# A change to a kernel

A Trainium2 kernel in raw Bass. Each change is traced through the code before it is run; then its result is given, and at the end why.

## The inputs

From the reference program:

~~~python
D_MODEL = 1024
BATCH = 1
SEQ = 256
DEPTH = 1
CHUNK = 64
EPS = 1e-6
GLA_HEADS = 4
GLA_DK = 128
GLA_DV = 128
GLA_LOWRANK = 16
GLA_TAU = 16.0
GLA_QK = GLA_HEADS * GLA_DK
GLA_V = GLA_HEADS * GLA_DV
SGU_GROUPS = 4
SGU_GROUP_DIM = 128
SGU_BLOCK = 128
SGU_W = SGU_GROUPS * SGU_GROUP_DIM
PEER_HEADS = 8
PEER_DKEY = 256
PEER_NKEYS = 128
PEER_TOPK = 16
PEER_EXPERTS = PEER_NKEYS * PEER_NKEYS
PEER_TOKEN_BLOCK = 128
IN_COLS = (GLA_QK, GLA_QK, GLA_V, GLA_V, GLA_LOWRANK, SGU_W, SGU_W, D_MODEL, D_MODEL)
IN_WIDTH = sum(IN_COLS)
ATTN_HEADS = 8
ATTN_QK_DIM = 32
ATTN_V_DIM = 2 * ATTN_QK_DIM
ATTN_WIDTH = ATTN_HEADS * ATTN_V_DIM
Q_BLOCK = 128
SSM_HEADS = 16
SSM_HEAD_DIM = 64
SSM_WIDTH = SSM_HEADS * SSM_HEAD_DIM
SSM_GROUPS = 2
SSM_HEADS_PER_GROUP = SSM_HEADS // SSM_GROUPS
SSM_STATE = 128
CONV_WIDTH = 4
CHUNK_2 = 128
MIX_WIDTH = ATTN_WIDTH + SSM_WIDTH
D_FF = 2816
Q_COLS = ATTN_HEADS * 2 * ATTN_QK_DIM
K_COLS = ATTN_HEADS * 2 * ATTN_QK_DIM
def setup_inputs(seed=0):
    out = dict(first_inputs(seed))
    for name, value in second_inputs(seed + 1).items():
        if name != "x":
            out[name + "_2"] = value
    return out
def setup_inputs(seed=0):
    import zlib
    import numpy as np
    out = dict(_drawn_inputs(seed))
    spreads = {}
    factors = {'gla_norm_g': 7.925,
     'sgu_ln_g': 11.824,
     'sgu_ln_b': 11.82,
     'sgu_b': 8.311,
     'lambda_q1_2': 8.0,
     'lambda_k1_2': 6.248,
     'lambda_k2_2': 45.925,
     'attn_subln_g_2': 3.068,
     'conv_b_2': 3.429,
     'ffn2_post_g_2': 3.571,
     'norm2_g': 2.829}
    for name, (base, spread) in spreads.items():
        noise = np.random.default_rng([zlib.crc32(name.encode()), seed]).standard_normal(out[name].shape)
        drawn = base * np.exp(spread * noise) if base else spread * noise
        out[name] = __import__('jax').numpy.asarray(drawn.astype(out[name].dtype))
    for name, factor in factors.items():
        out[name] = (out[name] * factor).astype(out[name].dtype)
    return out
~~~

## The kernel

This version passes the check below. Parts that the changes do not touch are left out, as marked.

~~~python
import math
from contextlib import ExitStack
import concourse.bass as bass
from concourse import mybir
P = 128
T, D = 256, 1024
NT, NK = T // P, D // P
RING = 3
PART = 1024
ITEM = 2 * PART
NBUF = 3
EPS = 1e-6
# ... lines 13 to 15 left out
SPARSE = 96
# ... lines 17 to 31 left out
SSM_H, SSM_G, SSM_P = 16, 2, 64
XC = 12
CONVW = 4
# ... lines 35 to 49 left out
S_MIX = S_FFA + 3 * NF
S_XB, S_AQ, S_AK, S_AV, S_ZZ = (S_MIX + 4 * n for n in (0, 3, 4, 5, 6))
# ... lines 52 to 64 left out
def _part(main=None, other=None):
    global _parts, _counted
    if main is None and other is None:
# ... lines 68 to 132 left out
_use(("cum", "act"), *[(f"ss{i}", "act") for i in range(4)], ("cb", "dve"))
_by_feature("ak0", "ak1", "dve", "dve")
_use(*[(f"ss{i}", "act") for i in range(4, 8)])
for _r in range(4):
    _use(*[(f"at{i}", "dve") for i in range(4 * _r, 4 * _r + 4)])
# ... lines 138 to 151 left out
MAIN_AT = {name: i for i, (name, _) in enumerate(MAIN)}
# ... lines 153 to 179 left out
for _name, _k in TSTAGES:
    for _j in range(_k):
        _i = T_AT[_name] + _j
        if _name in FOUR_BANKS:
            T_BANK.append((6, 7, 4, 5)[(_j + 2 * (_name == "yb")) % 4])
        elif _name == "ffa":
            T_BANK.append(_j)
        elif _name == "ext":
            T_BANK.append((4, 5, 0, 1)[_j])
        else:
            T_BANK.append(SSM_BANKS[_j] if _name == "ssm" else 6 + _i % 2)
STREAMS = {"n1": (0, "norm1"), "ya": (0, "gla"), "yb": (4, None), "mg": (0, None), "n2": (0, "norm2"),
           "ffa": (0, "ffa"), "mix": (0, "mix"), "att": (0, "subln"), "ssm": (0, "ssm"), "ffb": (0, "ffb")}
STREAM_AT, _n = {}, 0
for _name, _k in TSTAGES:
    if _name in STREAMS:
        STREAM_AT[_name] = _n
        _n += _k
def reader_of(stage, j):
    return {"pt": 1, "ext": 0}.get(stage, (T_AT[stage] + j) % 2)
def reads_upto(i, who):
    return sum(1 for _, e in MAIN[:i + 1] if e == who)
def program(nc, x, panels1, experts, peer_u, peer_v, ffa, panels2, ffb, cols, conv_cols, w_low, w_gate_up, w_sgu, k12,
            w_dt, row_ln, row_post, row_small, row_lam, out):
    f32 = mybir.dt.float32
    u32 = mybir.dt.uint32
    ALU = mybir.AluOpType
    ACT = mybir.ActivationFunctionType
    AX = mybir.AxisListType.X
    f32r = mybir.dt.float32r
    bf16 = mybir.dt.bfloat16
    ctx = ExitStack()
    with ctx:
        def sb(name, shape, dt=f32):
            return ctx.enter_context(nc.sbuf_tensor(name, shape, dt))
        def sem(name):
            return ctx.enter_context(nc.semaphore(name))
        raw = sb("raw", [P, RING, ITEM])
        weights_at = nc.sbuf_base
        whi = sb("whi", [P, NBUF, PART], f32r)
# ... lines 220 to 226 stand in the diff
        xt_plain = nc.alloc_sbuf_tensor_at("xt_plain", [P, 2 * NK * T], f32, offset=xt_at)
        XTh, XTl = XT[:, :, 0, :], XT[:, :, 1, :]
        HAh, HAl = sb("HAh", [P, 2, T], f32r), sb("HAl", [P, 2, T], f32r)
        sel = sb("sel", [P, 3, T])
        i1T, i2T, gT = sel[:, 0], sel[:, 1], sel[:, 2]
        ident = sb("ident", [P, P])
        C = sb("C", [P, NCOLS + 2])
        small = sb("small", [P, 24])
        nst = small[:, 0:20].rearrange("p (a n) -> p a n", a=2)
        warm = [small[:, 20 + n:21 + n] for n in range(4)] + [C[:, NCOLS:NCOLS + 1]]
        eps = C[:, NCOLS + 1:NCOLS + 2]
        ps = ctx.enter_context(nc.psum_tensor("ps", [P, 8, 512], f32))
        hst = arena[:, P * T - 64:].rearrange("p (a b n) -> p a b n", a=2, b=2)
        def col(name, k=0):
            a, n = COLS[name]
            k = k % n if n == 1 else k
            assert k < n
            return C[:, a + k:a + k + 1]
        class Cut:
            def __init__(self, at=0):
                self.at = at
            def __call__(self, *dims):
                n = math.prod(dims)
                v = arena[:, self.at:self.at + n]
                self.at += n
                assert self.at <= P * T - 64, self.at
                if len(dims) == 2:
                    v = v.rearrange("p (a b) -> p a b", a=dims[0])
                if len(dims) == 3:
                    v = v.rearrange("p (a b c) -> p a b c", a=dims[0], b=dims[1])
                return v
        QP_AT = 2 * D
        CONST_AT = 28096
        TAIL_AT = 29440
        WORK_AT = P * TD
        cut = Cut()
        XN = cut(NT, D)
        Kk, V, R, SU, SV = (cut(NT, 512) for _ in range(5))
        GA, GB = cut(NT, D), cut(NT, D)
        L, ZA, O, OSQ = (cut(NT, 512) for _ in range(4))
# ... lines 267 to 271 left out
        cut = Cut(QP_AT)
        QP = cut(16, T)
        cut = Cut(CONST_AT)
# ... lines 275 to 281 left out
        assert cut.at <= TAIL_AT
        G = Cut()(P, TD)
        cut = Cut(WORK_AT)
        XF = cut(NK, TD)
        XROWS = Cut(cut.at)(3, D)
# ... lines 287 to 290 left out
        IOTA = cut(P)
        PST = cut(NT, PEER_H)
        assert cut.at <= CONST_AT
        SEL = Cut(WORK_AT + NK * TD + D + 2 * 16 * P)(SPARSE)
        OT = Cut(WORK_AT + NK * TD + 3 * D)(NK, T)
        cut = Cut(CONST_AT)
        IDF, GS = cut(16, TOPK), cut(NT, P)
        IA, IB = cut(P), cut(P)
        CIA = cut(P).bitcast(u32)
        assert cut.at <= CONST_AT + P + 512 + T
        cut = Cut(TAIL_AT)
        BEST = cut(NT, P)
        CI = cut(NT, P).bitcast(u32)
        CAND = cut(2, 256)
        I1S, I2S = cut(NT, P), cut(NT, P)
        HS, AS = cut(PICKS), cut(PICKS)
        ROWS = cut(PICKS).bitcast(u32)
        GATES = Cut(TAIL_AT)(PICKS)
        DG = Cut(cut.at)(NT, P)
        PICK = cut(TOPK * P // 2).bitcast(bf16).rearrange("p (j n) -> p j n", j=TOPK)
        cut = Cut()
        XN2 = cut(NT, D)
        XRAW = cut(XC, T + CONVW - 1)
        XBC = cut(XC, T)
        Z = cut(NT, D)
        AQ, AK = cut(4, T), cut(4, T)
        AV = cut(NT, 512)
        XS, XD = cut(NT, D), cut(NT, D)
        PR = cut(4, 4, 384)
        AOUT = cut(NT, 512)
        YOFF = cut(D)
        BM = cut(2, P)
        CB = cut(4, P)
        MLE, MGT = cut(P), cut(P)
        DB = cut(384)
        WD = cut(NK, SSM_H)
        DT, DU, AD = cut(NT, SSM_H), cut(NT, SSM_H), cut(NT, SSM_H)
        ECUM = cut(3, SSM_H)
        SMALL = cut(3, SSM_H)
        LAM = cut(4, AT_D)
        LS = cut(8)
# ... lines 332 to 344 stand in the diff
        ASQ = prf[:, 3072:4096].rearrange("p (t n) -> p t n", t=NT)
        SSQ = Z
        HID, HAf = sel[:, 0:2], sel[:, 2]
        RSB, RSB2 = YOFF[:, 0:T], prf[:, 0:T]
        SQUARES = [Z, Cut(at_aout - 13312)(NT, D)]
        FG = XBC.rearrange("p c t -> p (c t)")[:, 0:D]
        ONE1 = [xt_plain[:, PART * b:PART * b + PART].rearrange("p (j c) -> p j c", j=ONES) for b in range(2)]
        ONE2 = xt_plain[:, ITEM:2 * ITEM].rearrange("p (b j c) -> p b j c", b=2, j=ONES)
        GATHERED = [t[:, b, :] for t in (hi_plain, lo_plain) for b in range(NBUF)]
        slot_ready = [sem(f"slot_ready{s}") for s in range(RING)]
        part_hi, part_lo, part_used = sem("part_hi"), sem("part_lo"), sem("part_used")
        xt_hi, xt_lo = sem("xt_hi"), sem("xt_lo")
        x_in = [sem(f"x_in{tt}") for tt in range(NT)]
        cols_in, low_in, consts_in, rows_in = sem("cols_in"), sem("low_in"), sem("consts_in"), sem("rows_in")
        final_in, post_in, mix_in, out_done = sem("final_in"), sem("post_in"), sem("mix_in"), sem("out_done")
        pool_const, pool_const2 = sem("pool_const"), sem("pool_const2")
        dve_step, act_step, dve_hidden = sem("dve_step"), sem("act_step"), sem("dve_hidden")
        main_done = sem("main_done")
        main_read = {"act": sem("main_read_act"), "dve": sem("main_read_dve")}
        t_done = sem("t_done")
        t_read = [sem("t_read_0"), sem("t_read_1")]
        norm_sq, norm_ms, norm_sd, norm_out = sem("norm_sq"), sem("norm_ms"), sem("norm_sd"), sem("norm_out")
        x_new, x_half, x_piece = sem("x_new"), sem("x_half"), sem("x_piece")
        yf_ready, rs_ready, rs_spread = sem("yf_ready"), sem("rs_ready"), sem("rs_spread")
        gla_abs, gla_ln, gla_l, gla_e = sem("gla_abs"), sem("gla_ln"), sem("gla_l"), sem("gla_e")
        gla_kd, gla_state = sem("gla_kd"), sem("gla_state")
        head_ms, head_sd = sem("head_ms"), sem("head_sd")
        ya_ready, vn_ready, yb_ready, merged, masked = (sem("ya_ready"), sem("vn_ready"), sem("yb_ready"),
                                                        sem("merged"), sem("masked"))
        top_shift, top_exp, sel_ready = sem("top_shift"), sem("top_exp"), sem("sel_ready")
        xf_ready, row_in, rows_ready = sem("xf_ready"), sem("row_in"), sem("rows_ready")
        xrow_ready, xrows_ready, sel_made = sem("xrow_ready"), sem("xrows_ready"), sem("sel_made")
        row_here = [sem(f"row_here{s}") for s in range(BUFS)]
        row_used, row_gelu, dots_done = sem("row_used"), sem("row_gelu"), sem("dots_done")
        turned_first, turned_second, tails_moved = sem("turned_first"), sem("turned_second"), sem("tails_moved")
        hot_ready, one_ready, one_scaled = sem("hot_ready"), sem("one_ready"), sem("one_scaled")
        beside_ones, beside_done = sem("beside_ones"), sem("beside_done")
        gate_mm, gate_out, gate_mul = sem("gate_mm"), sem("gate_out"), sem("gate_mul")
        gate_sum = sem("gate_sum")
        h_done, gelu_done, a_used = sem("h_done"), sem("gelu_done"), sem("a_used")
        small_split = sem("small_split")
        gu_done, silu_done, fa_ready, fa_used = sem("gu_done"), sem("silu_done"), sem("fa_ready"), sem("fa_used")
        fa_first = sem("fa_first")
        dt_abs, dt_ln, ad_ready = sem("dt_abs"), sem("dt_ln"), sem("ad_ready")
# ... lines 389 to 391 left out
        ta_ready, xd_ready, xds_ready, att_sq = sem("ta_ready"), sem("xd_ready"), sem("xds_ready"), sem("att_sq")
        w_ready, ssm_gated, ssm_sq, ssm_y = sem("w_ready"), sem("ssm_gated"), sem("ssm_sq"), sem("ssm_y")
        def bank(name):
            return ps[:, MAIN_BANK[MAIN_AT[name]]]
        def claim(pe, name):
            i = before_in(MAIN_BANK, MAIN_AT[name])
            if i is not None:
# ... lines 399 to 409 left out
        def t_claim(pe, stage, j):
            i = before_in(T_BANK, T_AT[stage] + j)
            if i is not None:
# ... lines 413 to 455 left out
        def rest_part(eng, p):
            eng.wait_ge(part_hi, p + 1)
            eng.tensor_tensor(low_weights(p), half(item_of(p), p % 2), whi[:, buf(p), :].bitcast(f32),
                              ALU.subtract).then_inc(part_lo, 1)
        block = ctx.enter_context(nc.Block())
        @block.sync
        def _(sp):
# ... lines 463 to 477 left out
            def load(item, src):
                before = before_in(ITEM_SLOT, item)
                if before is not None:
# ... lines 481 to 497 left out
            sp.dma_start(FG, row_post[0:1, :].broadcast_to([P, D])).then_inc(final_in, 16)
# ... lines 499 to 507 left out
        def _(pool):
# ... lines 509 to 518 left out
            pool.affine_select(out=MDEC, in_=MDEC, compare_op=ALU.is_gt, fill=0.0, base=0,
                               pattern=[[-1, P]], channel_multiplier=1).then_inc(pool_const, 1)
            pool.wait_ge(pool_const, 8)
            pool.affine_select(out=MDEC[:, 0:CH], in_=MDEC[:, 0:CH], compare_op=ALU.is_ge, fill=0.0, base=CH - 1,
                               pattern=[[0, CH]], channel_multiplier=-1).then_inc(pool_const, 1)
            pool.affine_select(out=C2[:, 0:1], in_=C2[:, 0:1], compare_op=ALU.is_ge, fill=0.0, base=CH - 1,
                               pattern=[[0, 1]], channel_multiplier=-1).then_inc(pool_const, 1)
            pool.affine_select(out=C2[:, 1:2], in_=C2[:, 1:2], compare_op=ALU.is_ge, fill=0.0, base=-CH,
                               pattern=[[0, 1]], channel_multiplier=1).then_inc(pool_const, 1)
            pool.wait_ge(rows_in, 16 * 3)
            for g in range(4):
                pool.affine_select(out=WS[:, g, 0:CH], in_=WS[:, g, 0:CH], compare_op=ALU.is_ge, fill=0.0,
                                   base=CH - 1, pattern=[[0, CH]], channel_multiplier=-1).then_inc(masked, 1)
            pool.wait_ge(merged, 4)
            pool.wait_ge(part_lo, S_WQ + 2)
            for p in range(S_WQ + 2, S_EXP):
                rest_part(pool, p)
            pool.wait_ge(main_done, MAIN_AT["sc7"] + 1)
            pool.memset(G[:, FIRST:FIRST + BESIDE, :], 1.0).then_inc(beside_ones, 1)
            pool.wait_ge(rows_ready, 1)
            for n in range(2 * PICKS):
                if n >= BUFS:
                    pool.wait_ge(row_used, n - BUFS + 1)
                pool.indirect_dma_start(
                    out=GATHERED[n % BUFS], out_offset=None, in_=(peer_u, peer_v)[n // PICKS][:, :],
                    in_offset=bass.IndirectOffsetOnAxis(ap=ROWS[:, n % PICKS:n % PICKS + 1], axis=0))\
                    .then_inc(row_here[n % BUFS], 16)
            pool.wait_ge(x_new, 2)
            pool.memset(MLE, 1.0).then_inc(pool_const2, 1)
            pool.memset(MGT, 1.0).then_inc(pool_const2, 1)
            pool.memset(XRAW[:, :, 0:CONVW - 1], 0.0).then_inc(pool_const2, 1)
            pool.iota(DB[:, 0:P], pattern=[[1, P]], base=0, channel_multiplier=-1,
                      allow_small_or_imprecise_dtypes=True).then_inc(pool_const2, 1)
            pool.iota(DB[:, P:384], pattern=[[1, T]], base=-P, channel_multiplier=-1,
                      allow_small_or_imprecise_dtypes=True).then_inc(pool_const2, 1)
            pool.wait_ge(pool_const2, 5)
            pool.affine_select(out=MLE, in_=MLE, compare_op=ALU.is_ge, fill=0.0, base=0,
                               pattern=[[1, P]], channel_multiplier=-1).then_inc(pool_const2, 1)
            pool.affine_select(out=MGT, in_=MGT, compare_op=ALU.is_gt, fill=0.0, base=0,
                               pattern=[[-1, P]], channel_multiplier=1).then_inc(pool_const2, 1)
            pool.affine_select(out=DB[:, 0:P], in_=DB[:, 0:P], compare_op=ALU.is_ge, fill=-1e32, base=0,
# ... lines 560 to 565 stand in the diff
                for _ in range(n):
                    pe.matmul(out[:, 0:P], ident[:, :], ident[:, :], start=True, stop=True)
            def transposes(stage, srcs, norm=None, waits=None, pieces=None, scales=None, pairs=None, keep={}):
                for j in pairs or range((len(srcs) + 3) // 4):
                    t_claim(pe, stage, j)
                    keep_busy(t_bank(stage, j), keep.get(j, 0))
                    if waits is not None:
                        pe.wait_ge(*waits(j))
                    four = list(enumerate(srcs[4 * j:4 * j + 4]))
                    for n, (q, s) in enumerate(four[0::2] + four[1::2]):
                        if norm is not None and j == 0 and n in (0, 2):
                            pe.wait_ge(norm_out, 2 * norm + n // 2 + 1)
                        if pieces is not None and j % 2 == 0 and n in (0, 2):
                            pieces(j + n // 2)
                        if scales is None:
                            last = pe.transpose(t_bank(stage, j)[:, P * q:P * q + P], s, ident[:, :])
                        else:
                            last = pe.matmul(t_bank(stage, j)[:, P * q:P * q + P], s, scales[:, q % 2, :], start=True,
                                             stop=True)
                    last.then_inc(t_done, 1)
            def tile_transposes(stage, src, arrive, scales=None, order=range(NT), keep={}):
                pairs = dict(TSTAGES)[stage]
                for j in range(pairs):
                    t_claim(pe, stage, j)
                for tt in order:
                    for j in range(pairs):
                        keep_busy(t_bank(stage, pairs - 1 if (tt, j) == (1, 2) else 0)[:, P:2 * P], keep.get((tt, j), 0))
                        arrive(tt, j // 2)
                        for q in range(2):
                            c = slice(P * (2 * q + tt), P * (2 * q + tt) + P)
                            k = 2 * j + q
                            if scales is None:
                                last = pe.transpose(t_bank(stage, j)[:, c], src[:, tt, P * k:P * k + P], ident[:, :])
                            else:
                                last = pe.matmul(t_bank(stage, j)[:, c], src[:, tt, P * k:P * k + P], scales[:, tt, :],
                                                 start=True, stop=True)
                        if tt == order[-1]:
                            last.then_inc(t_done, 1)
            def tiles(src, n):
                return [src[:, tt, P * k:P * k + P] for k in range(n) for tt in range(NT)]
            def products(out, stationary, moving, w_moving, start, stop):
                (xh, xl, x3), (wh, wl) = (stationary, moving) if w_moving else (moving, stationary)
                for n, (w, x) in enumerate(((wh, xh), (wh, xl), (wl, x3))):
# ... lines 609 to 665 left out
            def wide_panel(names, p, chunks, start=True, order=range(4), claims=False, ends=True, acts=stream_acts):
                for n, k in enumerate(chunks):
# ... lines 668 to 707 left out
            def spread_scales(i, out):
                for tt in range(NT):
                    last = pe.matmul(out[:, P * tt:P * tt + P], nst[:, i % 2, 8 + tt:9 + tt].broadcast_to([P, P]),
# ... lines 711 to 757 left out
            for tt in range(NT):
                for j, name in enumerate((f"oe{tt}", f"oo{tt}")):
# ... lines 760 to 866 left out
            for c in range(P):
# ... lines 868 to 870 left out
                for k in range(NK):
                    at = T * (k % 2) + SPARSE
                    last = pe.matmul(t_bank("ffa", k // 2)[:, at:at + TD], w[:, P * k:P * k + P], G[:, c, :], start=False,
# ... lines 874 to 896 left out
            def feed_forward(s0, base, outs, between=None):
# ... lines 898 to 901 left out
                def gate_up(f, p, lo, b, wait_bank=True, spread=False, between=None):
# ... lines 903 to 912 left out
                    if between is not None:
# ... lines 914 to 956 left out
            turn_back(1)
            keep_busy(ps[:, 6], 2)
            new_stream("ffa")
            feed_forward(S_FFA, 0, [f"fa{i}" for i in range(4)], between=lambda: (turn_back(2), turn_back(3)))
            tile_transposes("mix", X, lambda tt, hf: pe.wait_ge(x_piece, 2 * tt + hf + 1), keep=PIECES)
            new_stream("mix")
            pe.wait_ge(small_split, 2)
            claim(pe, "dt")
            keep_busy(bank("dt"), 5)
            for k in range(NK):
                chunk_in(k)
                c = slice(SSM_H * k, SSM_H * k + P)
                last = products(bank("dt")[:, 0:T], (HAh[:, 0, c], HAl[:, 0, c]),
                                (XTh[:, k], XTl[:, k], XTh[:, k]), False, k == 0, k == NK - 1)
            last.then_inc(main_done, 1)
            claim(pe, "xb0")
            claim(pe, "xb2")
            for c in range(2):
                pe.wait_ge(part_lo, S_XB + c + 1)
                u_part(bank("xb0")[:, T * c:T * c + T], S_XB + c).then_inc(main_done if c else part_used, 1)
                if c == 0:
                    pe.wait_ge(rs_ready, 3)
                    spread_scales(1, bank("xb2"))
            read_out(pe, "dt")
            t_claim(pe, "dtt", 0)
            for tt in range(NT):
                last = pe.transpose(t_bank("dtt", 0)[:, SSM_H * tt:SSM_H * tt + SSM_H],
                                    DTT[0:SSM_H, P * tt:P * tt + P], ident[0:SSM_H, 0:SSM_H])
            last.then_inc(t_done, 1)
            for j in range(1, 6):
                by_feature([f"xb{j}"], S_XB + 2 * j)
            by_feature(["aq0", "aq1"], S_AQ)
            transposes("xs", [XBC[:, k, P * tt:P * tt + P] for k in range(8) for tt in range(NT)],
                       waits=lambda j: (conv_silu, j + 1))
            pe.wait_ge(conv_silu, 5)
            transposes("bm", [XBC[:, 8 + g, 0:P] for g in range(2)])
            pe.wait_ge(ad_ready, 1)
            pe.wait_ge(pool_const2, 9)
            claim(pe, "cum")
            for n, (m, c) in enumerate(((MLE, 0), (MLE, 1), (MGT, 0))):
# ... lines 997 to 1008 stand in the diff
            claim(pe, "cb")
            for c in range(2):
                for g in range(2):
                    last = pe.matmul(bank("cb")[:, P * (2 * c + g):P * (2 * c + g) + P],
                                     XBC[:, 8 + g, P * c:P * c + P], XBC[:, 10 + g, P * c:P * c + P], start=True,
                                     stop=True)
            last.then_inc(main_done, 1)
            by_feature(["ak0", "ak1"], S_AK)
            between_tokens(1)
            read_out(pe, "ak1")
            for i in range(16):
                r, g = i // 4, i % 4
                claim(pe, f"at{i}")
                rows = slice(AT_D * g, AT_D * g + AT_D)
                pe.matmul(bank(f"at{i}")[:, 0:P], AQ[rows, r, 0:P], AK[rows, r, 0:P], start=True, stop=True)
                pe.matmul(bank(f"at{i}")[:, P:384], AQ[rows, r, P:T], AK[rows, r, :], start=True,
                          stop=True).then_inc(main_done, 1)
                if g == 3:
                    token_part(["av0", "av1"], S_AV, r)
            def within_tokens(c):
                pe.wait_ge(w_ready, 2 * c + 2)
                pe.wait_ge(xd_ready, c + 1)
                for g in range(2):
                    name = f"yd{2 * c + g}"
                    claim(pe, name)
                    for j in range(8):
                        h = 8 * g + j
                        last = pe.matmul(bank(name)[:, SSM_P * j:SSM_P * j + SSM_P], W[c][:, h, :],
                                         XD[:, c, SSM_P * h:SSM_P * h + SSM_P], start=True, stop=True)
                    last.then_inc(main_done, 1)
            by_token(["zz0", "zz1"], S_ZZ)
            within_tokens(0)
            pe.wait_ge(xds_ready, 1)
            for g in range(2):
                claim(pe, f"st{g}")
                pe.matmul(bank(f"st{g}"), BM[:, g, :], XDS[:, 512 * g:512 * g + 512], start=True,
                          stop=True).then_inc(main_done, 1)
            read_out(pe, "av1")
            probabilities = [PR[:, h // 2, 2 * (h % 2), P * j:P * j + P] for h in range(AT_H) for j in range(3)]
            normalised = lambda j: (att_a, (4 * j + 3) // 6 + 1)
# ... lines 1049 to 1082 left out
        def _(act):
            steps = [0]
            parts = [0]
            def split_to(p):
                for q in range(parts[0], p + 1):
                    round_part(act, q)
                parts[0] = max(parts[0], p + 1)
# ... lines 1090 to 1103 left out
            def link(ins):
                steps[0] += 1
                ins.then_inc(act_step, 1)
                act.wait_ge(act_step, steps[0])
# ... lines 1108 to 1112 left out
            def norm_squares(i, parts, arrive=None):
                squares = (XN if i == 0 else SQUARES[i % 2]).rearrange("p t d -> p (t d)")
                for n, part in enumerate(parts):
                    if arrive:
                        arrive[n]()
                    w = part.shape[-1]
                    act.activation(squares[:, w * n:w * n + w], part, ACT.Square,
# ... lines 1120 to 1134 left out
            def tile_stats(i, parts, arrive):
                squares = SQUARES[i % 2].rearrange("p t d -> p (t d)")
                for n, part in enumerate(parts):
                    arrive[n]()
                    act.activation(squares[:, 512 * n:512 * n + 512], part, ACT.Square,
# ... lines 1140 to 1148 left out
            def turned(stage, pairs, dst, gain=None):
                for j in t_mine(1, stage, pairs):
                    turned_pair(stage, j)
                    for q in range(2):
                        k = 2 * j + q
                        last = act.activation(dst[:, k, :], t_bank(stage, j)[:, T * q:T * q + T], ACT.Copy,
                                              scale=1.0 if gain is None else gain(k))
# ... lines 1156 to 1174 left out
            act.dma_start(LNG, row_ln[0:1, :].broadcast_to([P, 512])).then_inc(rows_in, 16)
            act.dma_start(LNB, row_ln[1:2, :].broadcast_to([P, 512])).then_inc(rows_in, 16)
# ... lines 1177 to 1226 left out
            act.dma_start(XROWS[:, 0, :], row_post[4:5, :].broadcast_to([P, D])).then_inc(row_in, 16)
# ... lines 1228 to 1314 left out
            def mixing_loads():
                act.dma_start(PG, row_post[1:2, :].broadcast_to([P, D])).then_inc(post_in, 16)
                act.dma_start(WD, w_dt).then_inc(mix_in, 16)
                act.dma_start(CONV, conv_cols).then_inc(mix_in, 16)
                act.dma_start(SMALL, row_small.rearrange("(o a) n -> o a n", o=1).broadcast_to([P, 3, SSM_H]))\
                   .then_inc(mix_in, 16)
                act.dma_start(LAM, row_lam.rearrange("(o a) n -> o a n", o=1).broadcast_to([P, 4, AT_D]))\
                   .then_inc(mix_in, 16)
            def feed_forward(s0, base):
# ... lines 1324 to 1332 left out
                if base:
                    act.dma_start(PG, row_post[3:4, :].broadcast_to([P, D])).then_inc(post_in, 16)
# ... lines 1335 to 1371 left out
            act.dma_start(PG, row_post[2:3, :].broadcast_to([P, D])).then_inc(post_in, 16)
            def conv_first(j):
                split_to(S_XB + 2 * j + 4)
                read_out(act, f"xb{j}")
                for c in range(2 * j, 2 * j + 2):
                    last = act.activation(XBC[:, c, :], XRAW[:, c, CONVW - 1:], ACT.Identity,
                                          scale=CONV[:, c, CONVW - 1:CONVW], bias=CONV[:, c, CONVW:CONVW + 1])
# ... lines 1379 to 1399 left out
            split_to(S_AQ + 3)
# ... lines 1401 to 1407 left out
            read_done(act.activation(ECUM, b[:, 0:3 * SSM_H].rearrange("p (a h) -> p a h", a=3), ACT.Exp))
            def decays(c):
                for q in range(4):
                    b = take(f"ss{4 * c + q}")
# ... lines 1412 to 1418 left out
            for r in range(4):
                split_to(S_AV + r + 2 + max(r - 1, 0))
                act.wait_ge(att_max, r + 1)
                for i in range(4 * r, 4 * r + 4):
                    g = i % 4
                    for tt, seg in enumerate((slice(0, P), slice(P, 384))):
# ... lines 1425 to 1478 left out
        def _(dve):
            steps = [0]
            parts = [0]
            def split_to(p):
                for q in range(parts[0], p + 1):
                    if not pooled(q):
                        rest_part(dve, q)
                parts[0] = max(parts[0], p + 1)
# ... lines 1487 to 1500 left out
            def link(ins):
                steps[0] += 1
                ins.then_inc(dve_step, 1)
                dve.wait_ge(dve_step, steps[0])
# ... lines 1505 to 1555 left out
            def turned(stage, pairs, dst, gain=None):
                for j in t_mine(0, stage, pairs):
                    turned_pair(stage, j)
                    for q in range(2):
                        k = 2 * j + q
                        src = t_bank(stage, j)[:, T * q:T * q + T]
                        if gain is None:
# ... lines 1563 to 1566 left out
            def stream_lo(stage, pairs=None):
                c0, gain = STREAMS[stage]
                for j in pairs or range(dict(TSTAGES)[stage]):
                    turned_pair(stage, j)
                    dve.wait_ge(xt_hi, STREAM_AT[stage] + j + 1)
                    for q in range(2):
# ... lines 1573 to 1576 left out
                        last = dve.scalar_tensor_tensor(lo, t_bank(stage, j)[:, T * q:T * q + T],
                                                        col(gain, k) if gain else 1.0, hi.bitcast(f32), ALU.mult,
                                                        ALU.subtract)
                    last.then_inc(xt_lo, 1)
            def small_parts(src, n):
                w = src.rearrange("p k c -> p (k c)").unsqueeze(1).broadcast_to([P, n, P])
                hi, lo = (part[:, 0, 0:P * n].rearrange("p (a c) -> p a c", a=n) for part in (HAh, HAl))
                link(dve.tensor_copy(hi, w))
                dve.tensor_tensor(lo, w, hi.bitcast(f32), ALU.subtract).then_inc(small_split, 1)
# ... lines 1586 to 1598 left out
            for j in range(2):
                b = take(f"q{j}")
                read_done(dve.scalar_tensor_tensor(QT[:, 2 * j:2 * j + 2, :], b.rearrange("p (c t) -> p c t", c=2),
                                                   float(P) ** -0.5, RSB1.unsqueeze(1).broadcast_to([P, 2, T]),
# ... lines 1603 to 1609 left out
            for name, dst in (("k", Kk), ("v", V)):
                for tt in range(NT):
                    if name == "k" and tt == 0:
                        split_to(6)
                        dve.wait_ge(gla_ln, 1)
                        dve.tensor_tensor(L, L, ZA, ALU.subtract).then_inc(gla_l, 1)
# ... lines 1616 to 1633 left out
            for tt in range(NT):
                for j, name in enumerate((f"oe{tt}", f"oo{tt}")):
# ... lines 1636 to 1649 left out
            for tt in range(NT):
                ins = dve.tensor_scalar(SV[:, tt, :], SV[:, tt, :], MV[:, tt, 0:1], rs[:, tt:tt + 1], ALU.subtract,
# ... lines 1652 to 1654 left out
            link(dve.tensor_tensor(SV, SV, LNG.unsqueeze(1).broadcast_to([P, NT, 512]), ALU.mult))
            dve.tensor_tensor(SV, SV, LNB.unsqueeze(1).broadcast_to([P, NT, 512]), ALU.add).then_inc(vn_ready, 1)
# ... lines 1657 to 1664 left out
            link(dve.tensor_tensor(o8, o8, rs.unsqueeze(2).broadcast_to([P, 8, P]), ALU.mult))
# ... lines 1666 to 1767 left out
            def top_heads(i, tt):
# ... lines 1769 to 1772 left out
                for n, h in enumerate(heads):
                    ins = dve.tensor_tensor(CAND[:, n, :].rearrange("p (a b) -> p a b", a=TOPK),
                                            VAL[:, tt, 2 * h, :].unsqueeze(2).broadcast_to(sq),
                                            VAL[:, tt, 2 * h + 1, :].unsqueeze(1).broadcast_to(sq), ALU.add)
# ... lines 1777 to 1780 left out
            def picks(tt):
# ... lines 1782 to 1787 left out
                for side, (rank, dst) in enumerate(((IA, I1S), (IB, I2S))):
                    rank = rank.rearrange("p (h k) -> p h k", h=PEER_H)
                    idf = IDF.rearrange("p (h s) k -> p h s k", s=2)[:, :, side, :]
                    for j in range(TOPK):
                        ins = dve.scalar_tensor_tensor(PICK[:, j, :].rearrange("p (n k) -> p n k", k=TOPK), rank, float(j),
                                                       idf[:, :, j:j + 1].broadcast_to(ranks3), ALU.is_equal, ALU.mult)
# ... lines 1794 to 1802 left out
            for m in range(3):
                part = slice(32 * m, 32 * m + 32)
                ins = dve.scalar_tensor_tensor(ROWS[SPARSE:P, part], first[part, SPARSE:P], float(NKEYS), second[part, SPARSE:P],
# ... lines 1806 to 1812 left out
            dve.tensor_tensor(gs, best, best[:, :, 0:1].broadcast_to([P, NT * PEER_H, TOPK]), ALU.subtract)\
# ... lines 1814 to 1820 left out
            dve.tensor_tensor(gs, gs, pst.unsqueeze(2).broadcast_to([P, NT * PEER_H, TOPK]), ALU.mult)\
# ... lines 1822 to 1825 left out
            for m in range(3):
                part = slice(32 * m, 32 * m + 32)
                dve.tensor_copy(GATES[SPARSE:P, part], gates[part, SPARSE:P])
# ... lines 1829 to 1842 left out
            def hots(out, idx, g, n):
                shape = [P, n, P]
                t = SPARSE + g * ONES
                return dve.tensor_tensor(out, IOTA.unsqueeze(1).broadcast_to(shape),
                                         idx[:, t:t + n].unsqueeze(2).broadcast_to(shape), ALU.is_equal)
# ... lines 1848 to 1907 left out
            def feed_forward(s0, base):
# ... lines 1909 to 1932 left out
                def up_parts(f, b, wait_used=True, copied=5):
# ... lines 1934 to 1938 left out
                    dve.tensor_tensor(HAl[:, b, :], HAf, HAh[:, b, :].bitcast(f32), ALU.subtract)\
# ... lines 1940 to 1946 left out
                def last_times_up(f, b):
# ... lines 1948 to 1954 left out
                    dve.tensor_tensor(HAl[:, b, first], HAf[:, first], HAh[:, b, first].bitcast(f32), ALU.subtract)\
# ... lines 1956 to 1958 left out
                    dve.tensor_tensor(HAl[:, b, second], HAf[:, second], HAh[:, b, second].bitcast(f32), ALU.subtract)\
# ... lines 1960 to 1976 left out
                if not base:
                    for tt, done in enumerate((x_half, x_new)):
# ... lines 1979 to 1984 left out
                with dve.Fori(1, NF // 2 - 2, 1) as i:
                    for s in range(2):
                        f, p = i * 2 + s, s0 + 2 + 3 * s
                        for j in range(3):
                            q = p + j
                            dve.wait_ge(part_hi, f * 3 + (s0 + 3 + j))
                            dve.tensor_tensor(wlo[:, buf(q), :], half(item_of(q), q % 2),
                                              whi[:, buf(q), :].bitcast(f32), ALU.subtract).then_inc(part_lo, 1)
# ... lines 1993 to 2025 left out
            norm_root(5)
            dve.sem_inc(rs_ready, 1)
            split_to(S_XB + 2)
            dve.wait_ge(rs_spread, 3)
            link(dve.tensor_copy(RSB2, bank("xb2")[:, 0:T]))
            dve.wait_ge(mix_in, 16 * 4)
            b = take("dt")
            read_done(dve.tensor_tensor(DTT[0:SSM_H, :], b[0:SSM_H, 0:T], RSB2[0:SSM_H, :], ALU.mult))
            turned_pair("dtt", 0)
            link(dve.tensor_tensor(DT, t_bank("dtt", 0)[:, 0:2 * SSM_H].rearrange("p (t h) -> p t h", t=NT),
                                   SMALL[:, 0, :].unsqueeze(1).broadcast_to([P, NT, SSM_H]), ALU.add))
            dve.sem_inc(t_read[T_AT["dtt"] % 2], 1)
            dve.scalar_tensor_tensor(DU, DT, -1.0, DT, ALU.mult, ALU.max).then_inc(dt_abs, 1)
            link(dve.tensor_scalar(DT, DT, 0.0, None, ALU.max))
            lam = LAM.rearrange("p (a b) n -> p a b n", a=2)
            link(dve.tensor_tensor(lam[:, :, 0, :], lam[:, :, 0, :], lam[:, :, 1, :], ALU.mult))
            dve.tensor_reduce(LS[:, 0:2], lam[:, :, 0, :], AX, ALU.add).then_inc(lam_sum, 1)
            two = RSB2.unsqueeze(1).broadcast_to([P, 2, T])
            def conv_rows(j):
                b = take(f"xb{j}")
                read_done(dve.tensor_tensor(XRAW[:, 2 * j:2 * j + 2, CONVW - 1:], b.rearrange("p (c t) -> p c t", c=2),
                                            two, ALU.mult))
                split_to(S_XB + 2 * j + 4)
            def conv(j):
                read_out(dve, f"xb{j}")
                dve.wait_ge(conv_begun, j + 1)
                for w in range(CONVW - 1):
                    for c in range(2 * j, 2 * j + 2):
                        ins = dve.scalar_tensor_tensor(XBC[:, c, :], XRAW[:, c, w:w + T], CONV[:, c, w:w + 1],
                                                       XBC[:, c, :], ALU.mult, ALU.add)
                    if w < CONVW - 2:
                        link(ins)
                ins.then_inc(conv_out, 1)
            dve.wait_ge(pool_const2, 9)
            conv_rows(0)
            conv(0)
            split_to(S_XB + 5)
            conv_rows(1)
            conv(1)
            split_to(S_XB + 7)
            dve.wait_ge(dt_ln, 1)
# ... lines 2067 to 2073 stand in the diff
            for j in range(2, 6):
# ... lines 2075 to 2084 stand in the diff
                    read_done(dve.scalar_tensor_tensor(dst[:, 2 * j:2 * j + 2, :], b.rearrange("p (c t) -> p c t", c=2),
                                                       scale, two, ALU.mult, ALU.mult))
            def weights(c):
                after(f"ss{4 * c + 3}")
                for g in range(2):
                    w = W[c][:, 8 * g:8 * g + 8, :]
                    dve.tensor_tensor(w, w, CB[:, 2 * c + g, :].unsqueeze(1).broadcast_to([P, 8, P]), ALU.mult)\
                       .then_inc(w_ready, 1)
            def by_head(t):
                return t.rearrange("p (h n) -> p h n", h=SSM_H)
            def over_head(t):
                return t.unsqueeze(2).broadcast_to([P, SSM_H, SSM_P])
            heads("aq", AQ, float(AT_D) ** -0.5)
            after("cum")
            for c in range(2):
                dve.tensor_tensor(by_head(XD[:, c, :]), by_head(XS[:, c, :]), over_head(DT[:, c, :]), ALU.mult)\
                   .then_inc(xd_ready, 1)
            dve.wait_ge(pool_const2, 9)
            b = take("cb")
            read_done(dve.tensor_tensor(CB, b.rearrange("p (a l) -> p a l", a=4),
                                        MLE.unsqueeze(1).broadcast_to([P, 4, P]), ALU.mult))
            after("cb")
            weights(0)
            for c in range(2):
                ins = dve.tensor_tensor(by_head(XSKIP[:, c, :]), by_head(XS[:, c, :]), over_head(SMALL[:, 2, :]), ALU.mult)
                if c == 0:
                    split_to(S_AK + 2)
            link(ins)
            heads("ak", AK, 1.0)
            pr = PR.rearrange("p r g n -> p (r g) n")
            split_to(S_AV + 1)
            for r in range(4):
                for i in range(4 * r, 4 * r + 4):
                    g = i % 4
                    h = 2 * r + g // 2
                    dve.wait_ge(main_done, MAIN_AT[f"at{i}"] + 1)
                    b = bank(f"at{i}")
                    read_done(dve.scalar_tensor_tensor(PR[:, r, g, :], DB, 2.0 ** (-8.0 * (h + 1) / AT_H), b[:, 0:384],
                                                       ALU.mult, ALU.add))
                if r == 3:
                    split_to(S_AV + 5)
                read_out(dve, f"at{4 * r + 3}")
# ... lines 2127 to 2130 left out
            def normalise(r):
# ... lines 2132 to 2137 left out
                for i in (4 * r + 1, 4 * r + 3):
                    for tt, seg in enumerate(segs):
# ... lines 2140 to 2142 left out
                for i in (4 * r, 4 * r + 2):
                    for tt, seg in enumerate(segs):
# ... lines 2145 to 2161 left out
            for g in range(2):
                b = arrived(dve, f"yo{g}")
                e = ECUM[:, 1, 8 * g:8 * g + 8].unsqueeze(2).broadcast_to([P, 8, SSM_P])
# ... lines 2165 to 2177 left out
            for tt in range(NT):
                b = take(f"ao{tt}")
                ins = dve.tensor_tensor(AOUT[:, tt, :].rearrange("p (h v) -> p h v", h=AT_H),
                                        b.rearrange("p (h v) -> p h v", h=AT_H),
                                        rs[:, 8 * tt:8 * tt + 8].unsqueeze(2).broadcast_to([P, AT_H, AT_V]), ALU.mult)
# ... lines 2183 to 2208 left out
def kernel(**inputs):
# ... lines 2210 to 2233 left out
    def ffn(n):
# ... lines 2235 to 2237 left out
        steps = np.concatenate([gu[1:-3], down[:-4]], axis=1).reshape(-1, P, PART)
        return items(np.concatenate([gu[0], steps, gu[-3:].reshape(-1, P, PART), down[-4:, 0]]))
# ... lines 2240 to 2248 left out
    conv_cols = np.concatenate([a["conv_w_2"][0].reshape(CONVW, XC, P).transpose(2, 1, 0),
                                a["conv_b_2"][0].reshape(XC, P).T[:, :, None]], axis=2)
    arrays = {
# ... lines 2252 to 2258 left out
        "w_dt": w2[:, 4096:4112].reshape(NK, P, SSM_H).transpose(1, 0, 2),
# ... lines 2260 to 2273 left out
~~~

## The check

Each version is built for the chip and then run in the instruction-level simulator with its race detector on. The run must end, and the outputs must be finite and agree with the reference within bounds. A version can fail by a data race, a semaphore race, a deadlock, NaN or inf, wrong values, a read of memory that it has not written, or a refusal by the build. The simulator fills memory that was never written with NaN and refuses most reads of bytes that still belong to an earlier tile.

## Change 1, to the kernel above

~~~diff
--- before.py
+++ after.py
@@ -220,7 +220,10 @@
         wlo = sb("wlo", [P, NBUF, PART], f32r)
         hi_plain = nc.alloc_sbuf_tensor_at("hi_plain", [P, NBUF, PART], f32, offset=weights_at)
         lo_plain = nc.alloc_sbuf_tensor_at("lo_plain", [P, NBUF, PART], f32, offset=weights_at + 4 * NBUF * PART)
+        arena_at = nc.sbuf_base
         arena = sb("arena", [P, P * T])
+        ROUND_AT = 8224
+        arena_r = nc.alloc_sbuf_tensor_at("arena_r", [P, P * T - ROUND_AT], f32r, offset=arena_at + 4 * ROUND_AT)
         X = sb("X", [P, NT, D])
         xt_at = nc.sbuf_base
         XT = sb("XT", [P, NK, 2, T], f32r)
@@ -332,13 +335,24 @@
         AMAX, ASUM = cut(16, 2), cut(16, 2)
         PG = cut(D)
         SSTATE = cut(2, 512)
+        at_ta0 = cut.at
         TA0 = cut(SSM_H, P)
         CONV = cut(XC, CONVW + 1)
         DTT = cut(T)
+        ADH, ADL = cut(NT, SSM_H), cut(NT, SSM_H)
+        def rounded(n, at=None):
+            at = cut.at if at is None else at
+            cut.at = max(cut.at, at + n)
+            return arena_r[:, at - ROUND_AT:at - ROUND_AT + n]
+        adh = rounded(NT * SSM_H, cut.at - 2 * NT * SSM_H)
+        after_gt = rounded(P)
         prf = PR.rearrange("p a b c -> p (a b c)")
         AT = Cut(2048)(24, P)
         at_aout = 2048 + XC * (T + CONVW - 1) + XC * T + 2048 + 2048 + 1024 + 4096 + 6144
-        TA = [TA0, Cut(at_aout)(SSM_H, P)]
+        at_z = 2048 + XC * (T + CONVW - 1) + XC * T
+        at_pr = at_aout - 6144
+        TA = [[rounded(SSM_H * P, at) for at in ats]
+              for ats in ((at_ta0, at_z), (at_aout, at_pr + 3072))]
         W = [XN2.rearrange("p a b -> p (a b)").rearrange("p (h s) -> p h s", h=SSM_H), TA0]
         XDS = Cut(2048)(D)
         XSKIP = XBC[:, 0:8, :].rearrange("p c t -> p (c t)").rearrange("p (a d) -> p a d", a=NT)
@@ -560,6 +574,15 @@
                                pattern=[[-1, P]], channel_multiplier=1).then_inc(pool_const2, 1)
             pool.affine_select(out=DB[:, P:384], in_=DB[:, P:384], compare_op=ALU.is_ge, fill=-1e32, base=P,
                                pattern=[[-1, T]], channel_multiplier=1).then_inc(pool_const2, 1)
+            pool.wait_ge(pool_const2, 9)
+            pool.tensor_copy(after_gt, MGT).then_inc(pool_const2, 1)
+            pool.wait_ge(ad_ready, 1)
+            for c in range(2):
+                for part, steps in zip(TA[c], (ADH, ADL)):
+                    pool.tensor_tensor(part.rearrange("p (h l) -> p h l", h=SSM_H),
+                                       MLE.unsqueeze(1).broadcast_to([P, SSM_H, P]),
+                                       steps[:, c, :].unsqueeze(2).broadcast_to([P, SSM_H, P]), ALU.mult)\
+                        .then_inc(ta_ready, 1)
         @block.tensor
         def _(pe):
             def keep_busy(out, n):
@@ -997,12 +1020,13 @@
                 last = pe.matmul(bank("cum")[:, SSM_H * n:SSM_H * n + SSM_H], m, AD[:, c, :], start=True, stop=True)
             last.then_inc(main_done, 1)
             def between_tokens(c):
-                pe.wait_ge(ta_ready, c + 1)
+                pe.wait_ge(pool_const2, 10)
+                pe.wait_ge(ta_ready, 2 * c + 2)
                 for q in range(4):
                     claim(pe, f"ss{4 * c + q}")
-                    for j in range(4):
-                        last = pe.matmul(bank(f"ss{4 * c + q}")[:, P * j:P * j + P], TA[c][:, 4 * q + j, :], MLE,
-                                         start=True, stop=True)
+                    for n, part in enumerate(TA[c]):
+                        last = pe.matmul(bank(f"ss{4 * c + q}"), after_gt, part[:, 512 * q:512 * q + 512],
+                                         start=n == 0, stop=n == 1)
                     last.then_inc(main_done, 1)
             between_tokens(0)
             pe.wait_ge(conv_silu, 6)
@@ -2067,7 +2091,9 @@
             link(dve.tensor_tensor(DT, DT, DU, ALU.add))
             ins = dve.scalar_tensor_tensor(AD, DT, -1.0, SMALL[:, 1, :].unsqueeze(1).broadcast_to([P, NT, SSM_H]),
                                            ALU.mult, ALU.mult)
-            ins.then_inc(ad_ready, 1)
+            link(ins)
+            link(dve.tensor_copy(adh, AD.rearrange("p t h -> p (t h)")))
+            dve.tensor_tensor(ADL, AD, ADH, ALU.subtract).then_inc(ad_ready, 1)
             dve.wait_ge(lam_exp, 1)
             link(dve.tensor_tensor(LS[:, 4:5], LS[:, 3:4], LS[:, 2:3], ALU.subtract))
             link(dve.tensor_scalar(LS[:, 5:6], LS[:, 4:5], -LAMBDA_INIT, None, ALU.add))
@@ -2075,10 +2101,7 @@
                 conv_rows(j)
                 conv(j)
                 split_to(S_XB + 2 * j + 5)
-            for c in range(2):
-                split_to(S_AQ + 2 + c)
-                dve.tensor_tensor(TA[c], MGT.unsqueeze(1).broadcast_to([P, SSM_H, P]),
-                                  AD[:, c, :].unsqueeze(2).broadcast_to([P, SSM_H, P]), ALU.mult).then_inc(ta_ready, 1)
+            split_to(S_AQ + 3)
             def heads(name, dst, scale):
                 for j in range(2):
                     b = take(f"{name}{j}")
~~~

### Trace

1. The diff, hunk by hunk.
 - Hunk 1 records `arena_at` and makes `arena_r`, an f32r alias of the arena from word 8224 on.
 - Hunk 2 adds `ADH`, `ADL`, `adh` and `after_gt`. It turns `TA[c]` into a pair of f32r regions of 2048 words: (TA0, Z) and (AOUT+YOFF, PR+3072).
 - Hunk 3 has Pool copy `MGT` into `after_gt` (`pool_const2` to 10), wait on `ad_ready`, and write four TA parts (`ta_ready` to 4).
 - Hunk 4 has PE wait for 10 and for `2*c+2`, then run two 512-wide matmuls per `ss` bank.
 - Hunk 5 has DVE link AD, round it to `adh`, and form `ADL`.
 - Hunk 6 removes DVE's TA build and leaves `split_to(S_AQ+3)`.

2. Addresses in words. XN2 0-2048, XRAW +12*259=3108 to 5156, XBC +3072 to 8228, Z to 10276, AQ and AK to 12324, AV to 13348, XS and XD to 17444, PR +6144 to 23588, AOUT to 24612, YOFF to 25636, BM to 25892, CB to 26404, MLE and MGT to 26660, DB to 27044, WD to 27172. DT, DU, AD reach 27268, ECUM 27316, SMALL 27364, LAM 27492, LS 27500, AMAX and ASUM 27564, PG 28588, SSTATE 29612. Hence `at_ta0`=29612, TA0 to 31660, CONV to 31720, DTT to 31976, ADH to 32008, ADL to 32040. `after_gt` is 32040-32168, under the limit 32704 where `hst` starts.

3. Do the formulas agree with this? `at_z` = 2048+3108+3072 = 8228, and minus 8224 that is column 4 of `arena_r`. `at_aout` sums to 23588, and `at_pr` = 17444. `adh` is at 32040-64 = 31976, exactly ADH. The lo part of chunk 1 is 20516-22564, inside PR. The hi part of chunk 1 is 23588-25636 and stops where BM begins. The byte offset 4*8224 = 32896 is a multiple of 32, and the alias has 24544 columns against a largest use of 23944. No TA pair overlaps another.

4. Algebra. Before: out[l',l] = sum over m of MGT[m,l']·AD[m,h]·MLE[m,l]. Now the stationary operand is `after_gt` = MGT[m,l'], and the moving operand is MLE[m,l]·AD[m,h] at column 128h+l. The sum is the same. For q=0 the slice 0:512 holds heads 0-3; q=3 takes 1536:2048, heads 12-15. The old code put head 4q+j at bank column 128j, so the layout agrees.

5. PSUM flags. Two matmuls per bank use `start=n == 0, stop=n == 1`. The first clears and overwrites all 512 columns and the second adds. The Trainium skill's PSUM page limits an output to one 2 KiB bank, and 512 fp32 words fill one exactly. `claim` still precedes the pair.

6. Is precision lost? `adh` is AD rounded on an f32r write. `ADL` = AD - ADH is an f32 residue, rounded when Pool writes the lo part. Multiplying by 0 or 1 keeps both, and `after_gt` is exact. This is the same hi/lo split as the `products` path; the stationary operand needs no low part. The error stays at residue level.

7. Operand legality. Pool `tensor_tensor` with an f32r output from f32 inputs already occurs in `rest_part(pool, p)`. The step-0 broadcasts are ordinary later dims, and everything is in SBUF, so Pool touches no PSUM. Both matmul operands are f32r. The builder's view of an aliased allocation is not printed, but `hi_plain` is a similar alias.

8. DVE order. `link(ins)` waits for AD before `tensor_copy(adh, ...)`; the second `link` waits before `ADL` reads `ADH`. `ad_ready` rises with ADL's completion, so its one increment covers AD, ADH and ADL. PE's `wait_ge(ad_ready, 1)` before `cum` still holds.

9. `pool_const2` count: two memsets, the XRAW memset and two iotas make 5; four affine selects make 9. Pool waits for 9, then copies, giving 10. Could the tenth satisfy a wait for 9 early? No, since Pool itself waits for 9 before issuing it. The copy reads MGT after its select, and the TA products read MLE behind that same wait, so the GPSIMD cores' lack of a barrier between instructions does no harm.

10. `ta_ready`: c=0 gives 1 and 2, c=1 gives 3 and 4, all from Pool. PE waits for 2, then 4. Each Q7 core does its share of the four in order and completion needs all eight cores, so 2 means both parts of chunk 0.

11. Pool now writes the TA regions earlier, during DVE's convolutions. Who holds those bytes?
 - Z: `SQUARES[0]`, from even-numbered norms. The last before this is earlier than norm 5, whose `norm_root(5)` precedes `ad_ready` on DVE. Norm 5 uses `SQUARES[1]` at 10276-12324, beside it.
 - YOFF: `RSB`, which the mixing code replaces by `RSB2` at 17444-17700. The feed-forward reads of RSB appear to be in omitted lines; the printed order puts that phase before `ad_ready`.
 - PR+3072: RSB2 is only the first 256 words. `ASQ` comes with the attention output.
 The PEER uses of all these lie before `x_new` 2.
 Omitted ACT lines around the convolution could use scratch there; none is printed.

12. Later overwriters. W[1] is TA0, written from `ss4` on, after PE finished `between_tokens(0)`, since matmuls complete in program order. PR is first written after `main_done` of `at0`, issued after `between_tokens(1)`. Z is filled from `zz0`, issued later still. AOUT and YOFF take results of `ao` and `yo`, also later. Each is ordered by a PE increment.

13. `after_gt` at 32040-32168 is written once `x_new` reaches 2. PICK, starting near 31264 if PICKS is 96, covered those bytes, but it is used in the picking phase, well before. MLE's memset relies on the same wait. Apart from `ADH`, `ADL` and `hst`, nothing else printed in the second half lies above DTT.

14. Removed block: its waits were only inside `split_to`. The loop's last trip, j=5, already reaches S_XB+15, and S_AQ+3 = S_XB+12+3 = S_XB+15, so no split disappears. `heads("aq")` and its `part_lo` demand are served as before.

15. Deadlock? Pool waits on `ad_ready`, which DVE gives after conv(1) and `dt_ln`, none of which needs `ta_ready`. Pool has no work after the TA products. PE then waits on Pool, which waits on nothing later from PE. There is no cycle.

16. Weighing: no fault was met. The riskiest access is Pool's early write of TA[1] and of Z while the convolutions run. `pool.wait_ge(ad_ready, 1)` closes the past users, and PE program order before `at0` and `zz0` closes the future ones. Doubt remains over omitted scratch uses and the builder's f32r alias checks. The forecast is that the check will be passed.

Verdict before the run: it passes the check (chance of passing: 82 in 100).

### Result

The version read memory that it had not written, or went out of bounds.

~~~text
RuntimeError: Attempt to read data for sbuf tensor arena (id: 11) accessed memory that's potentially conflicting with
  - arena_r_51 (line 226, 
~~~

## Trying a fix

The message, which is cut, refuses a read through `arena` whose bytes conflict with `arena_r`. Line 226 is where `arena_r` is allocated, not the reading instruction. `adh` and `ADH` name the same words, 31976 to 32008, but through two tensors. DVE writes them with `link(dve.tensor_copy(adh, ...))` and then reads `ADH`, a cut of `arena`, in the `ADL` subtraction. The link orders the two, yet the bytes still belong to `arena_r`. The added `adh` line set this off. Pool's `steps` for the high parts repeats the slip. A repair can supply a read view of the tensor that was written. Redefining `ADH` once from `adh.bitcast(f32)` mends both readers, as `whi` is read. The other aliased regions, `after_gt` and `TA`, are read by PE through `arena_r`.

~~~diff
--- before.py
+++ after.py
@@ -346,4 +346,5 @@
             return arena_r[:, at - ROUND_AT:at - ROUND_AT + n]
         adh = rounded(NT * SSM_H, cut.at - 2 * NT * SSM_H)
+        ADH = adh.bitcast(f32).rearrange("p (t h) -> p t h", t=NT)
         after_gt = rounded(P)
         prf = PR.rearrange("p a b c -> p (a b c)")
~~~

Both reads of the rounded steps now go through `arena_r`, which wrote them, with the same 32 words and the same order of tile and head. No address, count or wait changes. The remaining risk is a left-out reader of Z, YOFF, PR or AOUT through `arena` before that region is rewritten, or a scratch race there. The printed order has the later writes come first, so a pass is likely. Chance of passing: 82 in 100.

The patched version passed the check.

The run confirms that reading the rounded steps through `arena_r` is accepted; the patched version was not run on a chip. The patch only quiets the check, since instructions, addresses and waits are those of the failing version. It gives up nothing of the change. The one new line changes the reads of DVE and Pool together, so no run tested either alone. The words cut for the first `ADH` stay in use as `adh`.

## Why change 1 failed

The words that DVE wrote through `adh`, a slice of `arena_r`, were read through `ADH`, a slice of `arena`. The message names these two tensors, and the patch that passed changes only that read view. The general rule, inferred from both, is that for most reads the simulator wants data read through the tensor that wrote it. Before the change `AD` was written and read as a slice of one tensor. The `link` between copy and subtract already gives the wait that the Trainium skill's Vector engine page requires, and `ad_ready` orders Pool. A chip sees the same bytes either way, so only the checker objects.

The trace in hindsight. Step 3 found the decisive fact, "`adh` is at 32040-64 = 31976, exactly ADH", and took the equality as a success. Step 8 then closed the read with "the second `link` waits before `ADL` reads `ADH`". That checks order but not the name under which the bytes were written. Step 7 waved the matter through with "`hi_plain` is a similar alias". The similarity fails: `GATHERED` uses `hi_plain` for whole gathered rows of its own, whereas `ADH` reads words just written as `adh`.

The printed code showed the safe form. `rest_part` reads `whi[:, buf(p), :].bitcast(f32)`, and `small_parts` reads `hi.bitcast(f32)`; each keeps the tensor and changes only the dtype.

Step 12 says PR is first written after `at0`, but `RSB2` is `prf[:, 0:T]` and is written earlier, as step 11 had it. That slip is harmless, because the TA part starts at `prf` word 3072.

To carry over. Where a change lays a second tensor over an existing one, check for each value that every read of it goes through the tensor that wrote it. A `bitcast` of the written slice does, while most reads through a same-address slice of the other tensor are refused by this simulator.
